# A change to a kernel

A Trainium2 kernel in Tile for eight cores. Each change is traced through the code before it is run; then its result is given, and at the end why.

## The inputs

From the reference program:

~~~python
D_MODEL = 1024
BATCH = 1
SEQ = 1024
DEPTH = 4
CTX_LEN = 256
GRID_W = 64
N_MIXERS = 3
WIDTH = D_MODEL
POOL_WINDOWS = (2, 4, 8, 16)
N_POOL_GROUPS = 4
POOL_GROUP = WIDTH // N_POOL_GROUPS
HEAD_DIM = 64
N_HEADS = WIDTH // HEAD_DIM
WIN_ROWS_MAX = 8
WIN_COLS = 16
CONV_WIDTH = 3
EPS = 1e-6
N_POOL_LAYERS = (DEPTH + 2) // 3
N_NA_LAYERS = (DEPTH + 1) // 3
N_CONV_LAYERS = DEPTH // 3
kernel_name = "hybrid_pool_natten_shortconv_dit"
_drawn_inputs = setup_float32
def setup_float32(seed: int = 0) -> dict:
    key = jax.random.key(0)
    ks = jax.random.split(key, 20)
    nrm = jax.random.normal
    d, w = D_MODEL, WIDTH
    return {
        "x": nrm(ks[0], (BATCH, SEQ, d), jnp.float32),
        "c": nrm(ks[1], (BATCH, d), jnp.float32),
        "ctx": nrm(ks[2], (BATCH, CTX_LEN, d), jnp.float32),
        "c_ctx": nrm(ks[3], (d,), jnp.float32),
        "norm_g": 1.0 + 0.02 * nrm(ks[4], (DEPTH, d), jnp.float32),
        "ada_w": 0.5 * d ** -0.5 * nrm(ks[5], (DEPTH, d, 3 * d), jnp.float32),
        "ada_b": 0.01 * nrm(ks[6], (DEPTH, 3 * d), jnp.float32),
        "pool_w_in": d ** -0.5 * nrm(ks[7], (N_POOL_LAYERS, d, 2 * w), jnp.float32),
        "pool_w_grp": POOL_GROUP ** -0.5 * nrm(ks[8], (N_POOL_LAYERS, N_POOL_GROUPS, POOL_GROUP, POOL_GROUP), jnp.float32),
        "pool_scale": 1.0 + 0.1 * nrm(ks[9], (N_POOL_LAYERS, w), jnp.float32),
        "pool_w_out": w ** -0.5 * nrm(ks[10], (N_POOL_LAYERS, w, d), jnp.float32),
        "na_w_in": d ** -0.5 * nrm(ks[11], (N_NA_LAYERS, d, 4 * w), jnp.float32),
        "na_rpb": 0.1 * nrm(ks[12], (N_NA_LAYERS, N_HEADS, 2 * WIN_ROWS_MAX - 1, 2 * WIN_COLS - 1), jnp.float32),
        "na_w_out": w ** -0.5 * nrm(ks[13], (N_NA_LAYERS, w, d), jnp.float32),
        "conv_w_in": d ** -0.5 * nrm(ks[14], (N_CONV_LAYERS, d, 4 * w), jnp.float32),
        "conv_dw": CONV_WIDTH ** -0.5 * nrm(ks[15], (N_CONV_LAYERS, CONV_WIDTH, w), jnp.float32),
        "conv_db": 0.01 * nrm(ks[16], (N_CONV_LAYERS, w), jnp.float32),
        "conv_w_out": w ** -0.5 * nrm(ks[17], (N_CONV_LAYERS, w, d), jnp.float32),
        "final_g": 1.0 + 0.02 * nrm(ks[18], (d,), jnp.float32),
    }
def setup_float32(seed=0):
    import zlib
    import numpy as np
    out = dict(_drawn_inputs(seed))
    spreads = {}
    factors = {'ctx': 2.981,
     'norm_g': 4.291,
     'ada_b': 3.778,
     'na_rpb': 8.0,
     'conv_db': 64.0,
     'final_g': 8.147}
    for name, (base, spread) in spreads.items():
        noise = np.random.default_rng([zlib.crc32(name.encode()), seed]).standard_normal(out[name].shape)
        drawn = base * np.exp(spread * noise) if base else spread * noise
        out[name] = __import__('jax').numpy.asarray(drawn.astype(out[name].dtype))
    for name, factor in factors.items():
        out[name] = (out[name] * factor).astype(out[name].dtype)
    return out
def setup_inputs():
    return {k: jnp.asarray(v).astype(jnp.bfloat16) for k, v in setup_float32(0).items()}
~~~

## The kernel

This version passes the check below. Parts that the changes do not touch are left out, as marked.

~~~python
import numpy as np
import ml_dtypes
import concourse.bass as bass
from concourse import mybir
BF = mybir.dt.bfloat16
H = mybir.dt.float16
F32 = mybir.dt.float32
ALU = mybir.AluOpType
ACTF = mybir.ActivationFunctionType
AX = mybir.AxisListType
GROUP = [list(range(8))]
EPS = 1e-6
# ... lines 13 to 64 left out
def kernel(tc, ins, outs):
# ... lines 66 to 82 left out
    tab_d = nc.inline_tensor(_h(32.0 * tab.reshape(1024, 864)), name="tab_c")
    ident_d = nc.inline_tensor(_h(np.eye(128)), name="ident_c")
    rest = np.concatenate([_perm(), cmask.reshape(128, 128), bmask.reshape(128, 1536)], axis=1)
    rest_d = nc.inline_tensor(_h(rest), name="rest_c")
    zero_d = nc.inline_tensor(_bf(np.zeros((2, 512))), name="zero_c")
    sp_pid = nc.sync.partition_id()
    a_pid = nc.scalar.partition_id()
    s_next = (sp_pid + 1) % 8
    s_prev = (sp_pid + 7) % 8
    v_pid = nc.vector.partition_id()
    v_next = (v_pid + 1) % 8
    v_prev = (v_pid + 7) % 8
    with (
        tc.tile_pool(name="const", bufs=1) as cp,
        tc.tile_pool(name="wts", bufs=1) as wp,
        tc.tile_pool(name="acts", bufs=1) as ap_,
# ... lines 99 to 104 stand in the diff
        def wdma(dst, src, after=None):
            d = nc.sync.dma_start(out=dst, in_=src)
            sync = mybir.DependencyInfo(mybir.DependencyClass.Sync, mybir.DependencyReason.DATA)
            if len(recent) >= 5:
                tc.add_manual_dep(d.ins, recent[-5], sync, reason="bounded queue")
            if after is not None:
                tc.add_manual_dep(d.ins, after, sync, reason="behind the exchange")
            recent.append(d.ins.name)
        def load_ada(l):
            t = wp.tile([128, 8, 384], BF, name="ada", bufs=2)
            v = ins["ada_w"][l].rearrange("(k p) n -> p k n", p=128)
            for k in range(0, 8, 4):
                wdma(t[:, k:k + 4, :], v[:, k:k + 4, :])
            return t
        ones = cp.tile([128, 128], H, name="ones")
        dve.memset(ones[:], 1.0)
        wz = ap_.tile([128, 512], BF, name="wz", tag="gs")
# ... lines 122 to 143 stand in the diff
        mhalf = cp.tile([128, 1], F32, name="mhalf")
        pool.memset(mhalf[:], -0.5)
        def load_half(src, src0, after=None):
            t = wp.tile([128, 8, 1024], BF, name="w16", bufs=4)
            v = src.rearrange("(k p) n -> p k n", p=128)
            for s in range(0, 1024, 512):
                for k in range(0, 8, 2):
# ... lines 151 to 161 stand in the diff
            for g in range(0, 4, 2):
                wdma(t[:, g:g + 2].rearrange("p g k n -> p (g k) n"), ins["pool_w_grp"][j, g:g + 2].rearrange("g (k p) n -> p (g k) n", p=128))
            return t
        w0u = load_half(ins["pool_w_in"][0], 0)
        prm_b = sp.tile([48, 128], BF, name="prm_b", tag="cv")
        rdram = dp.tile([2, 512], BF, name="rdram")
        wdma(rdram[:, 0:16], zero_d[:, 0:16])
        wdma(rdram[:, 481:512], zero_d[:, 0:31])
        wdma(rdram[:, 16:481], ins["na_rpb"][0].rearrange("h r c -> h (r c)"))
        restt = ap_.tile([128, 1792], H, name="restt", tag="tG")
        wdma(restt[:], rest_d[:, :])
        w0g = load_half(ins["pool_w_in"][0], 1024)
        wdma(prm_b[0:16, :], ins["pool_scale"].rearrange("l (k q) -> (l k) q", q=128))
        wdma(prm_b[16:40, :], ins["conv_dw"][0].rearrange("t (k q) -> (t k) q", q=128))
        wdma(prm_b[40:48, :], ins["conv_db"][0].rearrange("(k q) -> k q", q=128))
        rd = rdram[:]
        mflat = ap_.tile([128, 392], BF, name="mflat", tag="recvk")
        for h in range(2):
            src = bass.AP(rd.tensor, rd.offset + h * 512, [[31, 4], [1, 16], [1, 392]])
            wdma(mflat[h * 64:(h + 1) * 64, :], src)
        ada1 = load_ada(1)
# ... lines 183 to 189 stand in the diff
        dve.tensor_copy(cpr[:], c_ps[:, 0:16])
        ctan = sp.tile([128, 16], F32, name="ctan")
        act.activation(ctan[:], cpr[:], ACTF.Tanh, scale=0.5)
        csl = sp.tile([128, 16], F32, name="csl")
        dve.scalar_tensor_tensor(csl[:], ctan[:], 1.0, cpr[:], op0=ALU.add, op1=ALU.mult)
        cst = cp.tile([128, 8, 2], H, name="cst")
        dve.tensor_scalar(cst[:].rearrange("p k w -> p w k"), csl[:].rearrange("p (w k) -> p w k", w=2), 0.5, None, op0=ALU.mult)
        prm = cp.tile([128, 92], F32, name="prm")
        hprm = cp.tile([128, 48], F32, name="hprm")
        def params(src, p0, p1):
# ... lines 200 to 209 stand in the diff
                for k in range(8):
                    pe.matmul(ps[:, 2 * t:2 * t + 2], wt[:, k, t * 128:(t + 1) * 128], cst[:, k, :], start=k == 0, stop=k == 7)
            dve.tensor_tensor(
                send[:, i * 6:(i + 1) * 6].rearrange("p (t w) -> p t w", w=2),
                ps[:, 0:6].rearrange("p (t w) -> p t w", w=2),
                prm[:, 32 + 3 * l:35 + 3 * l].unsqueeze(2).broadcast_to([128, 3, 2]),
                op=ALU.add,
            )
        def mod_share(layers, send):
            m = len(layers) * 6
            allm = sp.tile([128, 8, 18], F32, name="mall", tag=f"mall{layers[0]}", bufs=1)
            with tc.collective(replica_groups=GROUP, shared_outs=[allm[:, :, 0:m]], sems=1) as cc:
                inc = cc.remote_dma_broadcast_einops(allm[:, :, 0:m], send[:, 0:m], remote_sem=cc.sems[0], repeat="R p f -> S p R f")
                cc.wait_inc(cc.sems[0], inc, acquire=[allm[:, :, 0:m]])
            out_ = {}
            for i, l in enumerate(layers):
                md = cp.tile([128, 24, 2], F32, name=f"md{l}")
                dve.tensor_copy(md[:].rearrange("p (R t) w -> p R (t w)", t=3), allm[:, :, i * 6:(i + 1) * 6])
                out_[l] = {}
                for w in range(2 if l < 2 else 1):
                    a = cp.tile([128, 8], F32, name=f"a{l}{w}")
                    dve.scalar_tensor_tensor(a[:], md[:, 8:16, w], 1.0, prm[:, 8 * l:8 * l + 8], op0=ALU.add, op1=ALU.mult)
                    out_[l][w] = (a, md[:, 0:8, w], md[:, 16:24, w])
            return out_
        def gate_row(l, w, gcol):
            rows = 128 if w == 0 else 32
            dg = sp.tile([128, 8, 128], H, name="dg", bufs=1)
            pool.tensor_tensor(dg[:], ident[:].unsqueeze(1).broadcast_to([128, 8, 128]), gcol.unsqueeze(2).broadcast_to([128, 8, 128]), op=ALU.mult)
            gt = ap_.tile([rows, 1024], H, name=f"gate{l}{w}", tag=f"gate{l if w == 0 else 2}", bufs=1)
            gp = pp.tile([128, 1024], F32, name="s2")
            for hh in range(2):
                pe.matmul(gp[0:rows, hh * 512:(hh + 1) * 512], ones[:, 0:rows], dg[:, hh * 4:(hh + 1) * 4, :].rearrange("p a b -> p (a b)"), start=True, stop=True)
# ... lines 242 to 248 stand in the diff
            for i, (c0, c1) in enumerate(segs):
                act.activation(junk[0:rows, c0:c1], src[:, c0:c1], ACTF.Square, accum_out=ss[:, i:i + 1])
            if len(segs) == 1:
                dve.tensor_scalar(ss[:, 0:1], ss[:, 0:1], 1024 * EPS, None, op0=ALU.add)
# ... lines 253 to 258 stand in the diff
            sends = [(x[0:8, :], eb[0:8]), (x[120:128, :], eb[32:40])]
            hc = ap_.tile([104, 1024], H, name="hc")
            pool.memset(hc[:], 0.0)
            with tc.collective(replica_groups=GROUP, shared_outs=[v for _, v in sends], sems=len(sends)) as cc:
# ... lines 263 to 274 stand in the diff
                (ac, bc, _) = mods[1]
            tx = ap_.tile([128, 640], H, name="tx", tag="tx")
            tc_ = ap_.tile([32, 160], H, name="tcx", tag="sendq")
            th_ = ap_.tile([104, 64], H, name="thx", tag="thx")
            rx = rms(x, 128, "x", ((0, 1024),) if c is not None else SEGS)
            dve.tensor_scalar(tx[:], tabt[:, 0:640], rx[:], None, op0=ALU.mult)
            if c is not None:
                rc = rms(c, 32, "c")
                dve.tensor_scalar(tc_[:], tabt[0:32, 640:800], rc[:], None, op0=ALU.mult)
            hrow = 104 if c is not None else 40
            hD = ap_.tile([128, 8, 4, nt], H, name="hD", tag="big1")
            hI = ap_.tile([128, 8, nt], H, name="hI", tag="tA")
            mixed_in = ap_.tile([128, 8, nt], H, name="uD", tag="tB")
# ... lines 288 to 293 stand in the diff
                for k in range(8):
                    ks = slice(k * 128, (k + 1) * 128)
                    t = pp.tile([128, 512], F32, name="pt")
                    pe.matmul(t[:, 0:128], x[:, ks], tx[:, 512:640], start=True, stop=True, skip_group_check=True)
                    if k % 2 or c is not None:
                        dve.tensor_scalar(hI[:, k, 0:128], t[:, 0:128], ax[:, k:k + 1], bx[:, k:k + 1], op0=ALU.mult, op1=ALU.add)
                    else:
                        act.activation(hI[:, k, 0:128], t[:, 0:128], ACTF.Identity, bias=bx[:, k:k + 1], scale=ax[:, k:k + 1])
            def stage_d():
                for k in range(8):
                    ks = slice(k * 128, (k + 1) * 128)
                    t = pp.tile([128, 512], F32, name="s2")
                    xd = t[:, 0:512].rearrange("p (g t) -> p g t", g=4)
                    pe.matmul(t[:, 0:512], x[:, ks], tx[:, 0:512], start=True, stop=False, skip_group_check=True)
                    pe.matmul(ends(xd, 128), hc[0:40, ks], th_[0:40, :], start=False, stop=True, skip_group_check=True)
                    if c is None:
                        if k % 2:
                            dve.tensor_scalar(hD[:, k, :, 0:128], xd, ax[:, k:k + 1], None, op0=ALU.mult)
                        else:
                            act.activation(hD[:, k, :, 0:128], xd, ACTF.Identity, scale=ax[:, k:k + 1])
# ... lines 314 to 326 stand in the diff
                    ps = pp.tile([128, 512], F32, name="mm")
                    for e in range(2):
                        n = 2 * g + e
                        for k in range(8):
                            pe.matmul(ps[:, e * nt:(e + 1) * nt], wu[:, k, n * 128:(n + 1) * 128], hD[:, k, g, :], start=k == 0, stop=k == 7)
# ... lines 332 to 338 stand in the diff
                        n = 2 * g + e
                        for k in range(8):
                            pe.matmul(ps[:, e * nt:(e + 1) * nt], wgt[:, k, n * 128:(n + 1) * 128], hI[:, k, :], start=k == 0, stop=k == 7)
                    th = sp.tile([128, 2 * nt], F32, name="th")
                    act.activation(th[:], ps[:, 0:2 * nt], ACTF.Tanh, scale=0.5)
                    dve.scalar_tensor_tensor(gs[:, 2 * g:2 * g + 2, :].rearrange("p a t -> p (a t)"), th[:], 1.0, ps[:, 0:2 * nt], op0=ALU.add, op1=ALU.mult)
            def stage_m():
                for g in range(4):
                    ps2 = pp.tile([128, 512], F32, name="pt")
                    for e in range(2):
                        n = 2 * g + e
                        for cc_ in range(2):
                            pe.matmul(ps2[:, e * nt:(e + 1) * nt], wg[:, g, cc_, e * 128:(e + 1) * 128], mixed_in[:, 2 * g + cc_, :], start=cc_ == 0, stop=cc_ == 1)
                    for e in range(2):
                        n = 2 * g + e
# ... lines 354 to 360 stand in the diff
                halo_scale()
                stage_d()
# ... lines 363 to 368 stand in the diff
            parts = []
            for (a, b), tag in zip(SEGS, ("s2", "mm", "pt")):
                y = pp.tile([128, 512], F32, name="y", tag=tag)
                for n in range(8):
                    pe.matmul(y[0:rows, 0:b - a], at[:, n, c0:c0 + rows], wo[:, n, a:b], start=n == 0, stop=n == 7)
                parts.append(y)
            return parts
        def residual(y, gate, src, rows):
            xn_ = ap_.tile([rows, 1024], H, name=f"res{rows}", tag="resx" if rows == 128 else "tV", bufs=2 if rows == 128 else 1)
            for (a, b), ps in zip(SEGS, y):
                tmp = sp.tile([128, 512], H, name="rtmp")
# ... lines 380 to 390 stand in the diff
        Tall = ap_.tile([128, 4, 28, 32], BF, name="Tall")
        T0, T1, T3 = Tall[:, :, 0:8, :], Tall[:, :, 8:20, :], Tall[:, :, 20:28, :]
        gates0 = {}
        def after_u():
# ... lines 395 to 402 stand in the diff
            act.copy(mtab[:], mps[:, 0:392])
            cmaskt = restt[:, 128:256].rearrange("p (a b) -> p a b", a=4)
            bmaskt = restt[:, 256:1792].rearrange("p (a r b) -> p a r b", a=4, r=12)
            for cb in range(4):
                def mview(i0, n):
                    o = 8 + joff[cb] + i0 * 31
                    m = mtab[:]
                    return bass.AP(m.tensor, m.offset + o, [list(m.ap[0]), [31, n], [1, 32]])
                cm = cmaskt[:, cb, :].unsqueeze(1).broadcast_to([128, 8, 32])
# ... lines 412 to 435 stand in the diff
                ks = slice(k * 128, (k + 1) * 128)
                ps = pp.tile([128, 512], F32, name="pt" if k % 2 else "mm")
                pe.matmul(ps[:, 0:n], src[:, ks], e[:], start=True, stop=True)
                if k % 2:
                    dve.tensor_scalar(hT[:, k, c0:c0 + n], ps[:, 0:n], a[:, k:k + 1], b[:, k:k + 1], op0=ALU.mult, op1=ALU.add)
# ... lines 441 to 448 stand in the diff
                        pe.matmul(ps[:, e * nt:(e + 1) * nt], wt[:, k, (n + e) * 128:(n + e + 1) * 128], hT[:, k, 0:nt], start=k == 0, stop=k == 7)
                dst = send[:, n:n + 2, :].rearrange("p a t -> p (a t)")
                if (n // 2) % 2:
                    act.mul(dst, ps[:, 0:2 * nt], scale)
                else:
                    dve.tensor_scalar(dst, ps[:, 0:2 * nt], scale, None, op0=ALU.mult)
            inc = cc.remote_dma_broadcast_einops(recv[:], send[:], remote_sem=sem, rearrange="R p S f -> S p R f")
            cc.wait_inc(sem, inc, acquire=[recv[:]])
        vT = ap_.tile([128, 8, 160], H, name="recvv")
        kT = ap_.tile([128, 8, 160], H, name="recvk")
        qT = ap_.tile([128, 8, 128], H, name="recvq")
        sv_ = ap_.tile([128, 8, 160], H, name="sendv", tag="tA")
# ... lines 461 to 469 stand in the diff
        def gate_proj(n):
            ps = pp.tile([128, 512], F32, name="mm")
            for e in range(2):
                for k in range(8):
                    pe.matmul(ps[:, e * 128:(e + 1) * 128], wg[:, k, (n + e) * 128:(n + e + 1) * 128], hT[:, k, 0:128], start=k == 0, stop=k == 7)
            th = sp.tile([128, 256], F32, name="th4", tag="th")
            act.activation(th[:], ps[:, 0:256], ACTF.Tanh, scale=0.5)
            dve.scalar_tensor_tensor(gs[:, n:n + 2, 0:128], th[:].rearrange("p (a t) -> p a t", a=2), 1.0, ps[:, 0:256].rearrange("p (a t) -> p a t", a=2), op0=ALU.add, op1=ALU.mult)
# ... lines 478 to 480 left out
        starts = (0, 8, 24, 32)
        QB = ap_.tile([128, 16, 128], H, name="QB", tag="big1")
        pool.memset(QB[:], 0.0)
        qrows = qT[:].rearrange("p r (s c) -> p (r s) c", s=2)
        for rb in range(4):
            for h in range(2):
# ... lines 487 to 492 stand in the diff
            eng = dve if cb % 2 else pool
            eng.tensor_copy(
                vG[:, cb * 4:cb * 4 + 4, :].rearrange("p g (r c) -> p (g r) c", r=4).rearrange("p (a b) c -> p a b c", b=2),
                tok4(vT, 0, 16, starts[cb], 32),
            )
            ps = pp.tile([128, 512], F32, name="mm")
# ... lines 499 to 511 stand in the diff
            for cb in range(4):
                nr = 8 if rb in (0, 3) else 12
                tiles.append(dict(rb=rb, cb=cb, nr=nr, kr0=(0, 0, 4, 8)[rb], tab=(T0, T1, T1, T3)[rb], nl=nr // 4, lw=nr * 32, nch=nr // 4 + 2))
        def scores(d):
            rb, cb, lw = d["rb"], d["cb"], d["lw"]
            s = pp.tile([128, 1024], F32, name="s2")
            loc = s[:, 512 - lw:512]
            q = QB[:, rb * 4 + cb, :]
            pe.matmul(loc, ident[:], d["tab"][:, cb].rearrange("p r j -> p (r j)"), start=True, stop=False)
            pe.matmul(loc, q, tok4(kT, d["kr0"], d["nr"], starts[cb], 32), start=False, stop=True)
# ... lines 522 to 528 stand in the diff
        def normalise(d):
            rc_ = sp.tile([128, 1], F32, name="rc_", bufs=4)
            dve.reciprocal(rc_[:], d["sm"][:])
# ... lines 532 to 538 stand in the diff
            flat = pT[:].rearrange("p a t -> p (a t)")
            half = d["nch"] * 64
            dve.tensor_copy(flat[:, 0:half], pt[:, 0:half])
            act.copy(flat[:, half:2 * half], pt[:, half:2 * half])
            d["pT"] = pT
        def values(d):
            rb, cb, nch, nl = d["rb"], d["cb"], d["nch"], d["nl"]
            o = pp.tile([128, 512], F32, name="mm")
            for h in range(2):
                hs = slice(h * 64, (h + 1) * 64)
                for c in range(nch):
                    vt = V[:, cb * 4 + d["kr0"] // 4 + c, hs] if c < nl else V[:, 16 + c - nl, hs]
                    pe.matmul(o[hs, 0:64], vt, d["pT"][:, c, hs], start=c == 0, stop=c == nch - 1)
            d["o"] = o
        def gather(d):
            rb, cb = d["rb"], d["cb"]
# ... lines 555 to 577 stand in the diff
        wcv = load_half(cw, 2048)
        oA = ap_.tile([128, 8, 128], H, name="oA", tag="cb_")
        with tc.collective(replica_groups=GROUP, shared_outs=[oA[:]], sems=1) as cc:
            inc = cc.remote_dma_broadcast_einops(oA[:], oT[:].rearrange("p (s r) c -> p s (r c)", s=8), remote_sem=cc.sems[0], rearrange="R p S f -> S p R f")
            cc.wait_inc(cc.sems[0], inc, acquire=[oA[:]])
        at = ap_.tile([128, 8, 160], H, name="at")
        for n in range(0, 8, 4):
            dve.tensor_tensor(at[:, n:n + 4, 0:128], oA[:, n:n + 4, :], gs[:, n:n + 4, 0:128], op=ALU.mult)
        y = out_proj(at, wo1, 0, 128)
        x2 = residual(y, gate1, x1, 128)
        warm(8, x2[:, 0:512])
        ex = scaled_eye(rms(x2, 128, "x", SEGS), 128, "x")
        hT = ap_.tile([128, 8, 130], H, name="hT2", tag="hT")
        (a, b, _) = mods[2][0]
        for k in range(8):
            ks = slice(k * 128, (k + 1) * 128)
            ps = pp.tile([128, 512], F32, name="pt" if k % 2 else "mm")
            pe.matmul(ps[:, 0:128], x2[:, ks], ex[:], start=True, stop=True)
            if k % 2:
                dve.tensor_scalar(hT[:, k, 1:129], ps[:, 0:128], a[:, k:k + 1], b[:, k:k + 1], op0=ALU.mult, op1=ALU.add)
            else:
                act.activation(hT[:, k, 1:129], ps[:, 0:128], ACTF.Identity, bias=b[:, k:k + 1], scale=a[:, k:k + 1])
        es = sp.tile([128, 2, 8], H, name="es", bufs=1)
        dve.tensor_copy(es[:, 0, :], hT[:, :, 1])
        dve.tensor_copy(es[:, 1, :], hT[:, :, 128])
        eb = ap_.tile([128, 10, 16], H, name="eb")
        pool.memset(eb[:, 0, :], 0.0)
        pool.memset(eb[:, 9, :], 0.0)
        with tc.collective(replica_groups=GROUP, shared_outs=[eb[:, 1:9, :]], sems=1) as cc:
            inc = cc.remote_dma_broadcast_einops(eb[:, 1:9, :], es[:].rearrange("p a k -> p (a k)"), remote_sem=cc.sems[0], repeat="R p f -> S p R f")
            cc.wait_inc(cc.sems[0], inc, acquire=[eb[:, 1:9, :]])
# ... lines 609 to 613 left out
        for n in range(0, 8, 2):
            ps = pp.tile([128, 512], F32, name="mm")
            for e in range(4):
                c0 = (n + e % 2) * 128
                wt = wcb if e >= 2 else wcg
                for k in range(8):
                    pe.matmul(ps[:, e * 128:(e + 1) * 128], wt[:, k, c0:c0 + 128], hT[:, k, 1:129], start=k == 0, stop=k == 7)
            th = sp.tile([128, 256], F32, name="th2", tag="th")
            act.activation(th[:], ps[:, 0:256], ACTF.Tanh, scale=0.5)
            g2 = sp.tile([128, 256], F32, name="g2")
            dve.scalar_tensor_tensor(g2[:], th[:], 1.0, ps[:, 0:256], op0=ALU.add, op1=ALU.mult)
            dve.tensor_tensor(bgs[:, n:n + 2, :].rearrange("p a t -> p (a t)"), g2[:], ps[:, 256:512], op=ALU.mult)
        at = ap_.tile([128, 8, 160], BF, name="at")
        for n in range(8):
            ps = pp.tile([128, 512], F32, name="pt" if n % 2 else "mm")
            for e in range(2):
                wt = wcv if e else wcc
                for k in range(8):
                    pe.matmul(ps[:, e * 130:(e + 1) * 130], wt[:, k, n * 128:(n + 1) * 128], hT[:, k, :], start=k == 0, stop=k == 7)
            cg = sp.tile([128, 130], F32, name="cg")
            act.copy(cg[:], ps[:, 0:130])
            cv = sp.tile([128, 130], F32, name="cv")
            dve.tensor_tensor(cv[:], cg[:], ps[:, 130:260], op=ALU.mult)
            t1 = sp.tile([128, 128], F32, name="t1")
            wcol = lambda t: hprm[:, 16 + t * 8 + n:16 + t * 8 + n + 1]
            act.activation(t1[:], cv[:, 1:129], ACTF.Identity, bias=hprm[:, 40 + n:41 + n], scale=wcol(1))
            dve.scalar_tensor_tensor(t1[:], cv[:, 0:128], wcol(0), t1[:], op0=ALU.mult, op1=ALU.add)
            dve.scalar_tensor_tensor(t1[:], cv[:, 2:130], wcol(2), t1[:], op0=ALU.mult, op1=ALU.add)
            pool.tensor_tensor(at[:, n, 0:128], t1[:], bgs[:, n, :], op=ALU.mult)
        y = out_proj(at, wo2, 0, 128)
        x3 = residual(y, gate2, x2, 128)
        warm(8, x3[:, 0:512])
        eb3 = wp.tile([128, 8, 1024], H, name="w16", bufs=4)
        w3g = load_half(ins["pool_w_in"][1], 1024)
        g3 = load_grp(1)
        w3u = load_half(ins["pool_w_in"][1], 0)
# ... lines 650 to 661 stand in the diff
        with tc.collective(replica_groups=GROUP, shared_outs=[every[:]], sems=1) as cc:
            inc = cc.remote_dma_broadcast_einops(every[:], fin[:], remote_sem=cc.sems[0], repeat="R p f -> S p R f")
            cc.wait_inc(cc.sems[0], inc, acquire=[every[:]])
        nc.sync.dma_start(out=out.rearrange("(r p) f -> p r f", p=128), in_=every[:])
~~~

## The check

Each version is built for the chip and then run in the instruction-level simulator with its race detector on. The run must end, and the outputs must be finite and agree with the reference within bounds. A version can fail by a data race, a semaphore race, a deadlock, NaN or inf, wrong values, a read of memory that it has not written, or a refusal by the build. The simulator fills memory that was never written with NaN and refuses most reads of bytes that still belong to an earlier tile. Tile gives a tile its slot at its first write; tiles of one tag take their slots in the order in which the code first writes them, while other ready work may be reordered; a deadlock over slots is found when the kernel is built.

## Change 1, to the kernel above

~~~diff
--- before.py
+++ after.py
@@ -99,6 +99,7 @@
         tc.tile_pool(name="small", bufs=2) as sp,
         tc.tile_pool(name="dscr", bufs=1, space=bass.MemoryType.DRAM) as dp,
         tc.psum_pool(name="ps", bufs=2) as pp,
+        tc.manual_schedule(engines={mybir.EngineType.PE, mybir.EngineType.Activation}),
     ):
         xin, cin = ins["x"][0], ins["ctx"][0]
         recent = []
@@ -122,22 +123,22 @@
         dve.memset(wz[:], 0.0)
         hc0 = ap_.tile([104, 1024], BF, name="hc0", tag="hc")
         dve.memset(hc0[:], 0.0)
+        ident = cp.tile([128, 128], H, name="ident")
+        nc.scalar.dma_start(out=ident[:], in_=ident_d[:, :])
         c_in = sp.tile([16, 128], BF, name="c_in", tag="t1")
         nc.scalar.dma_start(out=c_in[0:8, :], in_=ins["c"][0].rearrange("(k q) -> k q", q=128))
         nc.scalar.dma_start(out=c_in[8:16, :], in_=ins["c_ctx"].rearrange("(k q) -> k q", q=128))
         ada0 = load_ada(0)
-        ident = cp.tile([128, 128], H, name="ident")
-        nc.scalar.dma_start(out=ident[:], in_=ident_d[:, :])
         xb = ap_.tile([128, 1024], BF, name="xb")
         nc.sync.dma_start(out=xb[:], in_=xin[bass.ds(sp_pid * 128, 128), :])
+        tabt = cp.tile([128, 864], H, name="tabt")
+        nc.scalar.dma_start(out=tabt[:], in_=tab_d[bass.ds(a_pid * 128, 128), :])
+        cb_ = ap_.tile([32, 1024], BF, name="cb_")
+        nc.sync.dma_start(out=cb_[:], in_=cin[bass.ds(sp_pid * 32, 32), :])
         nc.sync.dma_start(out=hc0[0:8, :], in_=xin[bass.ds(s_next * 128, 8), :])
         nc.sync.dma_start(out=hc0[32:40, :], in_=xin[bass.ds(s_prev * 128 + 120, 8), :])
         nc.sync.dma_start(out=hc0[64:72, :], in_=cin[bass.ds(s_next * 32, 8), :])
         nc.sync.dma_start(out=hc0[96:104, :], in_=cin[bass.ds(s_prev * 32 + 24, 8), :])
-        cb_ = ap_.tile([32, 1024], BF, name="cb_")
-        nc.scalar.dma_start(out=cb_[:], in_=cin[bass.ds(a_pid * 32, 32), :])
-        tabt = cp.tile([128, 864], H, name="tabt")
-        nc.scalar.dma_start(out=tabt[:], in_=tab_d[bass.ds(a_pid * 128, 128), :])
         prm_a = sp.tile([44, 128], BF, name="prm_a", tag="cg")
         nc.gpsimd.dma_start(out=prm_a[0:32, :], in_=ins["norm_g"].rearrange("l (k q) -> (l k) q", q=128))
         nc.gpsimd.dma_start(out=prm_a[32:44, :], in_=ins["ada_b"].rearrange("l (t q) -> (l t) q", q=128))
@@ -151,11 +152,12 @@
                     wdma(t[:, k:k + 2, s:s + 512], v[:, k:k + 2, src0 + s:src0 + s + 512], after)
                     after = None
             return t
-        def load_wout(src):
+        def load_wout(src, after=None):
             t = wp.tile([128, 8, 1024], BF, name="wout", bufs=2)
             v = src.rearrange("(k p) n -> p k n", p=128)
             for k in range(8):
-                wdma(t[:, k:k + 1, :], v[:, k:k + 1, :])
+                wdma(t[:, k:k + 1, :], v[:, k:k + 1, :], after)
+                after = None
             return t
         def load_grp(j):
             t = wp.tile([128, 4, 2, 256], BF, name="wgrp", bufs=1)
@@ -183,7 +185,11 @@
         g0 = load_grp(0)
         wo0 = load_wout(ins["pool_w_out"][0])
         ada2 = load_ada(2)
-        wq = load_half(ins["na_w_in"][0], 0)
+        def warm(n, src):
+            ps = pp.tile([128, 512], F32, name="warm", tag="s2")
+            for _ in range(n):
+                pe.matmul(ps[:, 0:src.shape[1]], ones[:], src[:], start=True, stop=True)
+        warm(6, wz)
         c_ps = pp.tile([128, 512], F32, name="mm")
         pe.matmul(c_ps[:, 0:16], c_in[:], ident[0:16, 0:16], start=True, stop=True)
         cpr = sp.tile([128, 16], F32, name="cpr")
@@ -200,10 +206,6 @@
             ps = pp.tile([128, 512], F32, name="pt")
             pe.matmul(ps[:, 0:p1 - p0], src[:], ident[0:p1 - p0, 0:p1 - p0], start=True, stop=True)
             dve.tensor_copy(prm[:, p0:p1], ps[:, 0:p1 - p0])
-        def warm(n, src):
-            ps = pp.tile([128, 512], F32, name="pt")
-            for _ in range(n):
-                pe.matmul(ps[:, 0:src.shape[1]], wz[:, 0:128] if src is wz else ident[0:src.shape[0], :], src[:], start=True, stop=True)
         def mod_part(l, wt, send, i):
             ps = pp.tile([128, 512], F32, name="pt")
             for t in range(3):
@@ -242,7 +244,7 @@
             act.copy(gt[:], gp[0:rows, :])
             return gt
         SEGS = ((0, 512), (512, 768), (768, 1024))
-        def rms(src, rows, name, segs=((0, 1024),)):
+        def rms(src, rows, name, segs=((0, 1024),), full=False):
             junk = sp.tile([128, 1024], BF, name="junk", bufs=1)
             ss = sp.tile([rows, 3], F32, name="ss" + name)
             r = sp.tile([rows, 1], F32, name="rs" + name)
@@ -253,6 +255,8 @@
             else:
                 dve.scalar_tensor_tensor(ss[:, 1:2], ss[:, 0:1], 1024 * EPS, ss[:, 1:2], op0=ALU.add, op1=ALU.add)
                 dve.tensor_tensor(ss[:, 0:1], ss[:, 1:2], ss[:, 2:3], op=ALU.add)
+            if full:
+                dve.tensor_scalar(ss[:, 0:1], ss[:, 0:1], 1.0 / 1024, None, op0=ALU.mult)
             pool.tensor_tensor(r[:], ss[:, 0:1], mhalf[0:rows, :], op=ALU.pow)
             return r
         def exchange_edges(x, eb):
@@ -263,12 +267,13 @@
                 for (src, v), sm in zip(sends, cc.sems):
                     inc = cc.remote_dma_broadcast_einops(v, src, remote_sem=sm, repeat="R p f -> S p R f")
                     cc.wait_inc(sm, inc, acquire=[v])
+            return hc
+        def take_edges(hc, eb):
             for off, slot in ((0, v_next), (32, v_prev)):
                 dve.tensor_copy(hc[off:off + 8, :], eb[off:off + 8, bass.ds(slot, 1), :].rearrange("p a f -> p (a f)"))
-            return hc
         def ends(v, n):
             return bass.AP(v.tensor, v.offset, [list(v.ap[0]), [n, 4], [n - 8, 2], [1, 8]])
-        def pool_layer(j, x, c, hc, mods, wu, wgt, wg, after_u=None):
+        def pool_layer(j, x, c, hc, mods, wu, wgt, wg, eb=None, after_u=None, after_g=None):
             nt = 160 if c is not None else 128
             (ax, bx, _) = mods[0]
             if c is not None:
@@ -288,6 +293,8 @@
             gs = ap_.tile([128, 8, nt], H, name="gs")
             at = ap_.tile([128, 8, nt], H if j == 0 else BF, name="at")
             def halo_scale():
+                if c is None:
+                    take_edges(hc, eb)
                 rh = rms(hc[0:hrow, :], hrow, "h")
                 dve.tensor_scalar(th_[0:hrow, :], tabt[0:hrow, 800:864], rh[:], None, op0=ALU.mult)
             def stage_i():
@@ -314,13 +321,12 @@
                         continue
                     act.activation(hD[:, k, :, 0:128], xd, ACTF.Identity, scale=ax[:, k:k + 1])
                     t = pp.tile([128, 512], F32, name="pt")
-                    cd = t[:, 160:288].rearrange("p (g t) -> p g t", g=4)
+                    cd = t[:, 128:256].rearrange("p (g t) -> p g t", g=4)
                     pe.matmul(t[:, 0:128], x[:, ks], tx[:, 512:640], start=True, stop=True, skip_group_check=True)
-                    pe.matmul(t[:, 128:160], c[:, ks], tc_[:, 128:160], start=True, stop=True, skip_group_check=True)
-                    pe.matmul(t[:, 160:288], c[:, ks], tc_[:, 0:128], start=True, stop=False, skip_group_check=True)
+                    pe.matmul(t[:, 128:288], c[:, ks], tc_[:, 0:160], start=True, stop=False, skip_group_check=True)
                     pe.matmul(ends(cd, 32), hc[64:104, ks], th_[64:104, :], start=False, stop=True, skip_group_check=True)
                     dve.tensor_scalar(hI[:, k, 0:128], t[:, 0:128], ax[:, k:k + 1], bx[:, k:k + 1], op0=ALU.mult, op1=ALU.add)
-                    dve.tensor_scalar(hI[:, k, 128:160], t[:, 128:160], ac[:, k:k + 1], bc[:, k:k + 1], op0=ALU.mult, op1=ALU.add)
+                    dve.tensor_scalar(hI[:, k, 128:160], t[:, 256:288], ac[:, k:k + 1], bc[:, k:k + 1], op0=ALU.mult, op1=ALU.add)
                     dve.tensor_scalar(hD[:, k, :, 128:160], cd, ac[:, k:k + 1], None, op0=ALU.mult)
             def stage_u():
                 for g in range(4):
@@ -332,7 +338,7 @@
                     dve.tensor_copy(mixed_in[:, 2 * g:2 * g + 2, :].rearrange("p a t -> p (a t)"), ps[:, 0:2 * nt])
             def stage_g(midway=None):
                 for g in range(4):
-                    if g == 2 and midway is not None:
+                    if g == 3 and midway is not None:
                         midway()
                     ps = pp.tile([128, 512], F32, name="mm")
                     for e in range(2):
@@ -354,7 +360,8 @@
                         dve.scalar_tensor_tensor(at[:, n, :], ps2[:, e * nt:(e + 1) * nt], hprm[:, 8 * j + n:8 * j + n + 1], gs[:, n, :], op0=ALU.mult, op1=ALU.mult)
             if c is None:
                 stage_i()
-                stage_g(halo_scale)
+                with tc.manual_schedule(engines={mybir.EngineType.DVE}):
+                    stage_g(halo_scale)
                 stage_d()
                 stage_u()
             else:
@@ -363,6 +370,7 @@
                 stage_u()
                 after_u()
                 stage_g()
+                after_g()
             stage_m()
             return at
         def out_proj(at, wo, c0, rows):
@@ -380,11 +388,11 @@
                 dve.tensor_tensor(tmp[0:rows, 0:b - a], ps[0:rows, 0:b - a], gate[:, a:b], op=ALU.mult)
                 dve.tensor_tensor(xn_[:, a:b], tmp[0:rows, 0:b - a], src[:, a:b], op=ALU.add)
             return xn_
-        warm(8, wz)
         params(prm_a, 0, 44)
+        warm(4, wz)
         send0 = sp.tile([128, 18], F32, name="msend", bufs=2)
         mod_part(0, ada0, send0, 0)
-        warm(9, xb[:, 0:512])
+        warm(5, xb[:, 0:512])
         mods0 = mod_share([0], send0)[0]
         sendm = sp.tile([128, 18], F32, name="msend", bufs=2)
         joff = (8, 0, 0, -8)
@@ -395,8 +403,6 @@
             params(prm_b, 44, 92)
             dve.tensor_scalar(hprm[:], prm[:, 44:92], 0.5, None, op0=ALU.mult)
             mod_part(1, ada1, sendm, 0)
-            gates0[0] = gate_row(0, 0, mods0[0][2])
-            gates0[1] = gate_row(0, 1, mods0[1][2])
             mps = pp.tile([128, 512], F32, name="pt")
             pe.matmul(mps[:, 0:392], restt[:, 0:128], mflat[:], start=True, stop=True)
             mtab = ap_.tile([128, 392], F32, name="mtab", tag="recvv")
@@ -412,24 +418,30 @@
                 pool.tensor_tensor(T0[:, cb], mview(4, 8), cm, op=ALU.add)
                 pool.tensor_tensor(T3[:, cb], mview(0, 8), cm, op=ALU.add)
                 pool.tensor_tensor(T1[:, cb], mview(0, 12), bmaskt[:, cb], op=ALU.add)
-        at = pool_layer(0, xb, cb_, hc0, mods0, w0u, w0g, g0, after_u)
-        mod_part(2, ada2, sendm, 1)
-        mod_part(3, load_ada(3), sendm, 2)
+        mods = {}
+        def after_g():
+            mod_part(2, ada2, sendm, 1)
+            gates0[0] = gate_row(0, 0, mods0[0][2])
+            gates0[1] = gate_row(0, 1, mods0[1][2])
+        at = pool_layer(0, xb, cb_, hc0, mods0, w0u, w0g, g0, None, after_u, after_g)
+        ada3 = load_ada(3)
+        mod_part(3, ada3, sendm, 2)
         mods = mod_share([1, 2, 3], sendm)
+        wq = load_half(ins["na_w_in"][0], 0)
         wv = load_half(ins["na_w_in"][0], 2048)
         wk = load_half(ins["na_w_in"][0], 1024)
         wg = load_half(ins["na_w_in"][0], 3072)
-        wo1 = load_wout(ins["na_w_out"][0])
         y = out_proj(at, wo0, 0, 128)
         x1 = residual(y, gates0[0], xb, 128)
         yc = out_proj(at, wo0, 128, 32)
-        c1 = residual(yc, gates0[1], cb_, 32)
+        warm(6, x1[:, 0:512])
         def scaled_eye(r, rows, name):
             t = ap_.tile([rows, rows], H, name="se" + name, tag="tx" if rows == 128 else "thx")
             dve.tensor_scalar(t[:], tabt[0:rows, 512:512 + rows], r[:], None, op0=ALU.mult)
             return t
         hT = ap_.tile([128, 8, 160], H, name="hT")
         ex = scaled_eye(rms(x1, 128, "x", SEGS), 128, "x")
+        c1 = residual(yc, gates0[1], cb_, 32)
         def hidden(w, src, e, c0, n):
             (a, b, _) = mods[1][w]
             for k in range(8):
@@ -441,8 +453,11 @@
                 else:
                     act.activation(hT[:, k, c0:c0 + n], ps[:, 0:n], ACTF.Identity, bias=b[:, k:k + 1], scale=a[:, k:k + 1])
         hidden(0, x1, ex, 0, 128)
-        def proj_send(wt, nt, scale, send, recv, cc, sem):
+        ec = scaled_eye(rms(c1, 32, "c"), 32, "c")
+        def proj_send(wt, nt, scale, send, recv, cc, sem, midway=None):
             for n in range(0, 8, 2):
+                if n == 4 and midway is not None:
+                    midway()
                 ps = pp.tile([128, 512], F32, name="mm")
                 for e in range(2):
                     for k in range(8):
@@ -461,9 +476,7 @@
         sk_ = ap_.tile([128, 8, 160], H, name="sendk", tag="tB")
         sq_ = ap_.tile([128, 8, 128], H, name="sendq")
         with tc.collective(replica_groups=GROUP, shared_outs=[vT[:], kT[:], qT[:]], sems=3) as cc:
-            proj_send(wq, 128, 0.125, sq_, qT, cc, cc.sems[2])
-            ec = scaled_eye(rms(c1, 32, "c"), 32, "c")
-            hidden(1, c1, ec, 128, 32)
+            proj_send(wq, 128, 0.125, sq_, qT, cc, cc.sems[2], lambda: hidden(1, c1, ec, 128, 32))
             proj_send(wv, 160, 1.0, sv_, vT, cc, cc.sems[0])
             proj_send(wk, 160, 1.0, sk_, kT, cc, cc.sems[1])
         gs = ap_.tile([128, 8, 160], H, name="gs")
@@ -487,6 +500,8 @@
                 src = qrows[h * 64:(h + 1) * 64, rb * 4:(rb + 1) * 4, :].rearrange("p r (b c) -> p b r c", b=4)
                 dst = QB[h * 64:(h + 1) * 64, rb * 4:(rb + 1) * 4, h * 64:(h + 1) * 64].rearrange("p b (r c) -> p b r c", r=4)
                 (pool if h else dve).tensor_copy(dst, src)
+        gate_proj(0)
+        gate_proj(2)
         V = ap_.tile([128, 18, 128], H, name="V", tag="tV")
         vG = ap_.tile([128, 18, 128], H, name="vG", tag="tG")
         for cb in range(4):
@@ -499,13 +514,11 @@
             for rg in range(4):
                 pe.matmul(ps[:, rg * 128:(rg + 1) * 128], vG[:, cb * 4 + rg, :], ident[:], start=True, stop=True)
             act.copy(V[:, cb * 4:cb * 4 + 4, :].rearrange("p a t -> p (a t)"), ps[:])
-        vcopy = pool.tensor_copy(vG[:, 16:18, :].rearrange("p a (r c) -> p (a r) c", c=32), vT[:, :, 128:160])
+        pool.tensor_copy(vG[:, 16:18, :].rearrange("p a (r c) -> p (a r) c", c=32), vT[:, :, 128:160])
         ps = pp.tile([128, 512], F32, name="mm")
         for e in range(2):
             pe.matmul(ps[:, e * 128:(e + 1) * 128], vG[:, 16 + e, :], ident[:], start=True, stop=True)
         act.copy(V[:, 16:18, :].rearrange("p a t -> p (a t)"), ps[:, 0:256])
-        gate_proj(0)
-        gate_proj(2)
         oT = ap_.tile([128, 16, 64], H, name="oT", tag="xb")
         tiles = []
         for rb in range(4):
@@ -522,7 +535,7 @@
             pe.matmul(s[:, 512:768], q, kT[:, :, 128:160], start=True, stop=True)
             sv = s[:, 512 - lw:768]
             nm = sp.tile([128, 1], F32, name="nm", bufs=3)
-            dve.tensor_reduce(nm[:], sv, axis=AX.X, op=ALU.max, negate=True)
+            d["red"] = dve.tensor_reduce(nm[:], sv, axis=AX.X, op=ALU.max, negate=True)
             d["p"] = sp.tile([128, 640], H, name="p", bufs=4)
             d["sm"] = sp.tile([128, 1], F32, name="sm", bufs=4)
             act.activation(d["p"][:, 0:lw + 256], sv, ACTF.Exp, bias=nm[:], accum_out=d["sm"][:])
@@ -532,7 +545,7 @@
             p = d["p"][:, 0:d["lw"] + 256]
             pool.tensor_scalar(p, p, rc_[:], 0.5, op0=ALU.mult, op1=ALU.mult)
         def turn(d):
-            pT = sp.tile([128, 5, 128], H, name="pT", bufs=2)
+            pT = sp.tile([128, 5, 128], H, name="pT", bufs=3)
             pt = pp.tile([128, 1024], H, name="pt")
             for c in range(d["nch"]):
                 pe.transpose(pt[:, c * 128:(c + 1) * 128], d["p"][:, c * 128:(c + 1) * 128], ident[:])
@@ -555,23 +568,24 @@
             dve.tensor_copy(oT[:, rb * 4:(rb + 1) * 4, cb * 16:(cb + 1) * 16], d["o"][:, 0:64].rearrange("p (r c) -> p r c", r=4))
         LAG = 3
         ET = mybir.EngineType
-        with tc.manual_schedule(engines={ET.PE, ET.Activation, ET.DVE, ET.Pool}):
-            for i in range(16 + LAG):
-                if i >= LAG:
+        with tc.manual_schedule(engines={ET.DVE, ET.Pool}):
+            for i in range(17 + LAG):
+                if LAG <= i < 16 + LAG:
                     turn(tiles[i - LAG])
                 if i < 16:
                     scores(tiles[i])
-                if i >= LAG:
-                    values(tiles[i - LAG])
+                if i > LAG:
+                    values(tiles[i - LAG - 1])
                 if 1 <= i <= 16:
                     normalise(tiles[i - 1])
-                if i >= LAG:
-                    gather(tiles[i - LAG])
-                if i in (7, 11):
-                    gate_proj(4 + 2 * (i == 11))
+                if i > LAG:
+                    gather(tiles[i - LAG - 1])
+                if i in (8, 17):
+                    gate_proj(4 + 2 * (i == 17))
         gate1 = gate_row(1, 0, mods[1][0][2])
         cw = ins["conv_w_in"][0]
-        wcg = load_half(cw, 3072, vcopy.ins.name)
+        wo1 = load_wout(ins["na_w_out"][0], tiles[0]["red"].ins.name)
+        wcg = load_half(cw, 3072)
         wcb = load_half(cw, 0)
         wo2 = load_wout(ins["conv_w_out"][0])
         wcc = load_half(cw, 1024)
@@ -650,12 +664,11 @@
         wo3 = load_wout(ins["pool_w_out"][1])
         fing = ap_.tile([128, 1024], BF, name="fing", tag="recvv")
         nc.sync.dma_start(out=fing[:], in_=ins["final_g"][:].partition_broadcast(128))
-        pool.tensor_scalar(fing[:], fing[:], 32.0, None, op0=ALU.mult)
         hc = exchange_edges(x3, eb3)
-        at = pool_layer(1, x3, None, hc, mods[3], w3u, w3g, g3)
+        at = pool_layer(1, x3, None, hc, mods[3], w3u, w3g, g3, eb3)
         y = out_proj(at, wo3, 0, 128)
         x4 = residual(y, gate3, x3, 128)
-        r = rms(x4, 128, "x", SEGS)
+        r = rms(x4, 128, "x", SEGS, True)
         fin = ap_.tile([128, 1024], BF, name="fin", tag="recvk")
         dve.scalar_tensor_tensor(fin[:], x4[:], r[:], fing[:], op0=ALU.mult, op1=ALU.mult)
         every = wp.tile([128, 8, 1024], BF, name="w16", bufs=4)
~~~

### Trace

**Step 1. Hunks in order.**
1. `tc.manual_schedule(engines={PE, Activation})` spans the kernel: PE and ACT follow code order.
2. `ident`, `tabt` and `cb_` loads move; `cb_` goes to `nc.sync` with `sp_pid`.
3. `load_wout` gains `after`.
4. `wq` moves below `mod_share([1, 2, 3])`; `warm` moves up, uses `ones` and PSUM tag `s2`.
5. `rms` gains `full`; `fing` loses its factor 32.
6. `exchange_edges` is split; `take_edges` moves into `halo_scale`, now run at g == 3 under a DVE manual schedule.
7. The context matmuls in `stage_d` merge: `t[:, 128:288]`.
8. `gates0` and `mod_part(2)` move to `after_g`; `ada3` is named.
9. `c1`, `ec` and `hidden(1)` move; `hidden(1)` becomes a `midway` of `proj_send`.
10. `gate_proj(0)` and `gate_proj(2)` move before V.
11. The attention loop has 20 trips, values lag by 4, `pT` bufs 3; `wo1` waits for `red`.

**Step 2. Early loads and names.** `ident` is written by the ACT queue before `c_in`; its first reader, `pe.matmul(c_ps[:, 0:16], c_in[:], ident[0:16, 0:16]...)`, comes later in code. `cb_` reads `cin` at `sp_pid * 32`, 32 rows, the same rows as `a_pid * 32`. `ones` is memset before `warm(6, wz)`, and `wz` is zeroed before that. `warm` contracts 128 partitions on both operands for `wz`, `xb[:, 0:512]`, `x1[:, 0:512]`, `x2` and `x3`; the output is 512 fp32 = 2 KiB, one bank. Nobody reads it, so its values do not matter.

**Step 3. PSUM slots under fixed PE order.** `s2` takes 2 banks × 2, `mm` 1 × 2, `pt` 1 × 2: 8 banks, all of PSUM. With PE pinned to code order, does some matmul want a slot whose reader needs a later matmul? The critical place is after layer 0. `y` takes one slot of each of `s2`, `mm`, `pt`; `yc` takes the other of each. `x1 = residual(y, ...)` frees the first three. `warm(6, x1[:, 0:512])` needs an `s2` slot: it gets the one `y` held, and depends on `x1` anyway. The `yc` slots are held until `c1 = residual(yc, gates0[1], cb_, 32)`, now further down, but that needs only DVE, `gates0[1]` and finished matmuls. `hidden(0)` can begin in the slots `y` left. No reader waits for a later PE instruction.

**Step 4. Merged context matmul.** `tc_[:, 0:160]` puts D (0:128) at t 128:256 and I (128:160) at t 256:288. `cd = t[:, 128:256]` and `hI[:, k, 128:160]` reads `t[:, 256:288]`: both match. The written bits: the first matmul sets 0:128; the second has `start=True`, which by the Trainium skill's page on PSUM clears the bits of the whole bank × quadrants but not the data, then sets 128:288. The third, `ends(cd, 32)`, has `start=False` and names columns 128..255 only, all set, so it adds. Columns 0:128 lose bits, yet no later matmul accumulates there. The sums are right.

**Step 5. Final scale.** Before: (S + 1024·EPS)^-0.5 × 32·g. Now ss is multiplied by 1/1024 and the power gives 32·(S + 1024·EPS)^-0.5, times g. Equal. With three segments, `ss[:, 0:1]` holds the full sum before `if full`. `fing` goes directly from its DMA to the DVE read.

**Step 6. Edges of layer 3.** Is `hc` read before `take_edges` fills it? `halo_scale` calls `take_edges(hc, eb)` first when `c is None`, then `rms(hc[0:hrow, :])`, and `stage_d` follows. Rows 0:8 and 32:40 are copied; the rest come from `pool.memset(hc[:], 0.0)`. `eb` is passed as `eb3`; its rows 0:8 and 32:40 are acquired by `wait_inc`. DVE source and destination start on the same partition, 0 or 32. DVE order is g0, g1, g2, edges, g3; the ACT Square of `hc` stands before the g3 tanh, and the g3 matmuls need the `mm` slot of g1, whose readers precede. Layer 0 passes `None, after_u, after_g` in the right positions, and skips `take_edges`.

**Step 7. Weights and `ada`.** `w16` order: w0u, w0g, wq, wv, wk, wg; wk and wg wait for layer 0's readers, which stand earlier. `ada` has 2 slots: ada2 needs `mod_part(0)`, ada3 needs `mod_part(1)` in `after_u`. `mod_part(2)` sits before `stage_m`, and ada2's load is behind wo0, which has its own free slot. No cycle. `sendm` is filled in slices 0, 1, 2 before `mod_share`.

**Step 8. `hidden(1)` and `ec`.** At n == 4 of the wq projection, `hidden(1)` writes `hT` 128:160; wq reads 0:128 and wv reads 160 later. `ec` is defined before `proj_send` is called. `se` of 32 rows reuses `thx` after layer 0's `th_`. c1 in `tV` is read before V takes that tag.

**Step 9. Attention loop.** Trip 0: scores(0). Trip 3: turn(0), scores(3), normalise(2). Trip 4: turn(1), scores(4), values(0), normalise(3), gather(0). Trip 10: turn(7), scores(10), values(6). Trip 18: turn(15), values(14). Trip 19: values(15), gather(15). `p` (4 slots): scores(4) reuses that of tile 0 after turn(0) at trip 3. `pT` (3 slots): live are tiles i−3 and i−4. `s2`: scores(i) needs Exp and reduce of i−2, both earlier. `o` is gathered in the same trip, and `gate_proj` at 8 and 17 covers n = 4 and 6. Every wait points backward in code order on all four pinned engines. `pT` adds 1280 bytes; the SBUF total cannot be formed from the printed lines.

**Step 10. `wo1`.** `tiles[0]["red"]` is set in scores(0), before `load_wout` runs. The second `wout` slot is free. The DMA waits for a DVE reduce that does not need `wo1`; its first reader is `out_proj(at, wo1, 0, 128)`, which Tile orders on the DMA.

**Step 11. Nesting.** Two manual schedules now sit inside the outer one, on disjoint engines. How the builder treats nesting is not visible; no printed line refuses it.

**Step 12. Weighing.** No fault was found. The riskiest new access is the pinned PE allocating `s2` for `warm(6, x1[:, 0:512])` while `yc` still holds its slots; `x1 = residual(y, gates0[0], xb, 128)` frees the other and closes it. The forecast is a pass, with residual risk in unseen lines and the nested schedules.

Verdict before the run: it passes the check (chance of passing: 79 in 100).

### Result

The version passed the check.

## Why change 1 passed

A near version deadlocked:

~~~text
concourse.bass_interp.DeadlockException: Deadlock detected!
Tile dg_619 (needed by I-620, InstTensorTensor from kernel.py::239) is waiting for a slot of tag 'dg' (without tag= or offset=, a tile's tag is its name) of pool 'small' (bufs=1); all of that tag's slots are held by dg_612.
Tile gs_291 (needed by I-525, InstTensorScalarPtr from kernel.py::350) is waiting for a slot of tag 'gs' (without tag= or offset=, a tile's tag is its name) of pool 'acts' (bufs=1); all of that tag's slots are held by wz_121.
[cut]
~~~

From that version to this one:

~~~diff
--- before.py
+++ after.py
@@ -189,5 +189,5 @@
             ps = pp.tile([128, 512], F32, name="warm", tag="s2")
             for _ in range(n):
-                pe.matmul(ps[:, 0:src.shape[1]], wz[:, 0:128], src[:], start=True, stop=True)
+                pe.matmul(ps[:, 0:src.shape[1]], ones[:], src[:], start=True, stop=True)
         warm(6, wz)
         c_ps = pp.tile([128, 512], F32, name="mm")
~~~

The change could most easily have broken at the slot shared by `wz` and the layer's `gs`. `wz` carries `tag="gs"` in pool `acts` with bufs=1, so the first `gs` write must wait until every reader of `wz` is done. In this version those readers are `warm(6, wz)` and `warm(4, wz)`, both before layer 0. Later warm-ups take their stationary operand from `ones[:]`, which has its own slot in `const`.

The near version differs only in that operand: `wz[:, 0:128]`. Then `warm(6, x1[:, 0:512])`, and the calls on `x2` and `x3`, also read `wz`. `x1` needs `y`, which needs `at`, which needs `gs`: a cycle. The message names it: gs_291, needed by I-525, waits for the slot held by wz_121.

The dg_619 line is likely a consequence. PE is pinned to code order and stalls in `stage_g`, so the first `gate_row` in `after_g` cannot release dg_612.

The rule is that a tile releases its slot only after all its accessors, and the next tile of the tag takes it at its first write; code and message show it. The original kernel was protected by `ident[0:src.shape[0], :]` for every source other than `wz`. The deadlock was found at build, so no program would reach a chip.

The trace in hindsight. The forecast was right. Step 2 came nearest: it notes that `ones` is set before `warm(6, wz)`, but it looks at operand values and PSUM only. No step asks which slot `wz` holds or when its last reader runs, so the deciding risk, tag `gs` with bufs=1, was never closed. Step 3 follows the slot cycles of PSUM correctly: 2·2 + 2 + 2 = 8 banks. Step 9 recounts correctly, 5·128·2 = 1280 bytes for the third `pT`; its space sum was left open and the build now settles that it fits. Step 11 left the nested manual schedules open, and the result settles that the builder accepts them. The pass settles neither matter on a chip beyond that (not run).

To carry over. When a helper such as `warm` is given a new fixed operand, list every later call as a reader of that tile, and check whether its single-slot tag is needed by a tile on which one of those calls depends.
